# A change to a kernel

A Trainium2 kernel in raw Bass. Each change is traced through the code before it is run; then its result is given, and at the end why.

## The inputs

From the reference program:

~~~python
D_MODEL = 1024
BATCH = 1
SEQ = 256
DEPTH = 2
HEAD_DIM = 64
N_Q_HEADS = 8
N_KV_HEADS = 2
GROUP = N_Q_HEADS // N_KV_HEADS
WINDOW = 128
ATTN_BLOCK = WINDOW
Q_WIDTH = N_Q_HEADS * HEAD_DIM
KV_WIDTH = N_KV_HEADS * HEAD_DIM
NUM_BUCKETS = 32
MAX_DISTANCE = 128
CONV_CHANNELS = D_MODEL // 2
CONV_WIDTH = 31
EVEN_IN = Q_WIDTH + 2 * KV_WIDTH + 2 * CONV_CHANNELS
EVEN_CAT = Q_WIDTH + CONV_CHANNELS
LRU_WIDTH = D_MODEL
LRU_HEADS = 8
LRU_BLOCK = LRU_WIDTH // LRU_HEADS
LRU_CONV_WIDTH = 4
RG_LRU_C = 8.0
D_FF = 2816
RMS_EPS = 1e-6
LN_EPS = 1e-5
NEG_INF = -1e30
N_EVEN = (DEPTH + 1) // 2
N_ODD = DEPTH // 2
CHUNK = 64
Q_BLOCK = 128
SB_HEADS = 4
MLA_HEADS = 8
MLA_Q_RANK = 256
MLA_KV_RANK = 128
MLA_NOPE = 64
MLA_ROPE = 32
MLA_V = 64
ROPE_THETA = 10000.0
CK_HEADS = 4
CK_LEFT_CHUNKS = 8
REL_CLIP = 128
D_SB = SB_HEADS * HEAD_DIM
D_MLA = MLA_HEADS * MLA_V
D_CK = CK_HEADS * HEAD_DIM
D_MIX = D_SB + D_MLA + D_CK
IN_COLS = sum(IN_SIZES)
N_EXPERTS = 8
TOP_K = 2
def setup_inputs(seed=0):
    out = dict(first_inputs(seed))
    for name, value in second_inputs(seed + 1).items():
        if name != "x":
            out[name + "_2"] = value
    return out
def setup_inputs(seed=0):
    import zlib
    import numpy as np
    out = dict(_drawn_inputs(seed))
    spreads = {}
    factors = {'norm_ffn1': 2.808,
     'norm_mix': 2.686,
     'norm_ffn2': 3.775,
     'attn_sinks': 5.114,
     'conv_ln_g': 3.293,
     'conv_ln_b': 3.085,
     'gate_a_b': 8.0,
     'gate_x_b': 8.0,
     'mla_q_norm_2': 3.516,
     'mla_q_qknorm_2': 3.322,
     'mla_k_qknorm_2': 3.283,
     'ck_q_qknorm_2': 3.94,
     'ck_k_qknorm_2': 6.697}
    for name, (base, spread) in spreads.items():
        noise = np.random.default_rng([zlib.crc32(name.encode()), seed]).standard_normal(out[name].shape)
        drawn = base * np.exp(spread * noise) if base else spread * noise
        out[name] = jnp.asarray(drawn.astype(out[name].dtype))
    for name, factor in factors.items():
        out[name] = (out[name] * factor).astype(out[name].dtype)
    return out
~~~

## The kernel

This version passes the check below. Parts that the changes do not touch are left out, as marked.

~~~python
from contextlib import ExitStack, contextmanager
import numpy as np
import concourse.bass as bass
from concourse import mybir
F32 = mybir.dt.float32
F32R = mybir.dt.float32r
I32 = mybir.dt.int32
ALU = mybir.AluOpType
ACT = mybir.ActivationFunctionType
AX = mybir.AxisListType
P = 128
S = 256
NT = S // P
D = 1024
KT = D // P
# ... lines 16 to 23 left out
PIECE = 2048
N_RAW = 3
N_HL = 6
AHEAD = 3
LOOK = 255
# ... lines 29 to 34 stand in the diff
SCORES, PROBT = 11264, 12032
ROWS_AT, REL_AT, ONEHOT_AT, CKROW_AT, REV_AT, CKOUT_AT = 8192, 8576, 8704, 9088, 9472, 9856
INVF_AT, ANG_AT, LAM_AT = 10240, 10304, 10496
E_GP, E_KV, E_SQ, E_STD, E_CONV, E_QT, E_BIAS = 4096, 5240, 6144, 6400, 7168, 8192, 9216
E_DIAG = E_SQ
O_REC, O_GATE, O_XC, O_R, TMP2 = 4096, 6168, 8216, 10264, 12312
M_QTOK, M_KTOK, M_VTOK, M_QKT, M_OT, M_BIAS = 0, 1536, 3072, 4096, 8192, 10240
M_SB = M_OT + 2 * S
M_CK = M_QTOK
STICK_Z, STICK_L = M_QKT + 1024, M_QKT + 2560
M_SQ = M_OT + 2 * S
# ... lines 46 to 50 left out
COLS = {name: sum(n for _, n in COLUMN_SIZES[:i]) for i, (name, _) in enumerate(COLUMN_SIZES)}
# ... lines 52 to 66 left out
        self.q, self.sem, self.own = queue, sem, "own_" + name
        self.seen = {}
        self.it, self.per = None, {}
    def next(self, name, n=1):
        self.seen[name] = self.seen.get(name, 0) + n
        per = self.per.get(name, 0)
        assert self.it is None or per, name
        return self.at(self.seen[name], per)
# ... lines 75 to 77 left out
    def link(self, instruction):
        instruction.then_inc(self.sem[self.own], 1)
        self.q.wait_ge(self.sem[self.own], self.next(self.own))
    @contextmanager
    def loop(self, iterations, per):
        before = dict(self.seen)
# ... lines 84 to 101 left out
    m.hhi = sb("h_hi", KT * S, F32R)[:, :].rearrange("p (k s) -> p k s", k=KT)
    m.hlo = sb("h_lo", KT * S, F32R)[:, :].rearrange("p (k s) -> p k s", k=KT)
# ... lines 104 to 106 left out
    m.ones = sb("ones", P)
# ... lines 108 to 110 left out
    m.small = sb("small", 208)
# ... lines 112 to 115 left out
    m.banks = [ctx.enter_context(nc.psum_tensor(f"bank{i}", [P, 512], F32)) for i in range(8)]
    return m
ARENA = 12800
def take_view(m, at, n, pattern=None, **sizes):
    v = m.arena[:, at:at + n]
    return v if pattern is None else v.rearrange(pattern, **sizes)
def small(m, at, n=1):
    return m.small[:, at:at + n]
SS, STD, RSTD, EPS6, EPS5, CACT, SINK, IDLE = 0, 2, 4, 6, 7, 8, 16, 24
NM, DEN, ES, RDEN, MX = 26, 30, 34, 38, 42
SHC, GSC, LRUC = 48, 56, 64
# ... lines 127 to 129 left out
def gain(m, name, layer):
    at = COLS[name] + layer * 8
# ... lines 132 to 137 left out
def stream(a):
    pieces = []
    def columns(w, c, n=FC, at=0):
        kt = w.shape[0] // P
        src = w.rearrange("(k p) n -> p k n", p=P)[:, :, c:c + n]
        return lambda raw: raw[:, at:at + kt * n].rearrange("p (k n) -> p k n", k=kt), src
    def rows(w, r):
        src = w[r:r + 2 * P, :].rearrange("(k p) n -> p k n", p=P)
        return lambda raw: raw.rearrange("p (k n) -> p k n", k=2), src
    def head_columns(w, h, j):
        src = w.rearrange("(k p) n -> p k n", p=P)[:, :, 64 * h:64 * h + 64]
# ... lines 149 to 182 left out
    for layer in range(2):
# ... lines 184 to 201 left out
    at, out = [0] * N_RAW, []
# ... lines 203 to 206 left out
class Split:
    def __init__(self, eng, m, arrive):
        self.e, self.m, self.arrive, self.n = eng, m, arrive, 0
    def next_hi(self, nc):
# ... lines 211 to 217 left out
        hi = m.whi[:, n % N_HL * PIECE:(n % N_HL + 1) * PIECE]
        nc.scalar.activation(hi, raw, ACT.Copy).then_inc(e.sem["piece_hi"], 1)
        self.n += 1
    def next_lo(self, nc):
# ... lines 222 to 226 left out
        hi = m.whi[:, n % N_HL * PIECE:(n % N_HL + 1) * PIECE]
        lo = m.wlo[:, n % N_HL * PIECE:(n % N_HL + 1) * PIECE]
# ... lines 229 to 265 left out
def pool_program(nc, e, m, a, ada_sums):
# ... lines 267 to 287 left out
    acc, tmp = take_view(m, 2 * D, D), take_view(m, 3 * D, D)
    e.q.wait_ge(e.sem["c_ready"], e.next("c_ready"))
    for layer in range(2):
        w = a["ada_w_2"][layer].rearrange("(k p) n -> p k n", p=P)
        bias = a["ada_b_2"][layer:layer + 1, :]
# ... lines 293 to 308 left out
def load_program(nc, e, m, a, x_in, out_v, consts, pieces, ffn_w):
# ... lines 310 to 350 left out
        def step(pair, s, last=False):
# ... lines 352 to 367 left out
    done = set()
# ... lines 369 to 373 left out
        elif piece[0] not in done:
# ... lines 375 to 383 left out
class Tensor(Engine):
# ... lines 385 to 395 left out
        self.pair = 0
    def mm(self, out, l, r, start=True, stop=True):
        return self.nc.tensor.matmul(out, l, r, start=start, stop=stop)
# ... lines 399 to 412 left out
        at = n % N_HL * PIECE
# ... lines 414 to 434 left out
                        self.q.wait_ge(self.sem["hT_ready"], self.next("hT_ready"))
# ... lines 436 to 488 left out
    def features(self, w, tiles, bank, n=FC, first=False):
# ... lines 490 to 493 left out
                    self.q.wait_ge(self.sem["hT_ready"], self.next("hT_ready"))
# ... lines 495 to 522 left out
    def output(self, value, half, bank):
# ... lines 524 to 526 left out
        if half == 0 and self.pair >= 2:
            self.q.wait_ge(self.sem["outs_taken"], self.pair - 1)
        self.q.wait_ge(self.sem["probT_ready"], self.next("probT_ready"))
        o = bank[64 * half:64 * half + 64, :]
        self.mm(o[:, 0:P], value(0), pt[:, 0:P])
        self.mm(o[:, P:2 * P], value(0), pt[:, P:2 * P], True, False)
        last = self.mm(o[:, P:2 * P], value(1), pt[:, 2 * P:3 * P], False, True)
        if half:
            last.then_inc(self.sem["outs_ready"], 1)
            self.pair += 1
# ... lines 537 to 543 stand in the diff
            q, k, _, _, kind = heads[i]
            if i >= 2:
                if heads[i - 2][4] == "direct":
                    self.q.wait_ge(self.sem["exp_ready"], self.exps + i - 1)
                else:
                    self.taken += 1
                    self.q.wait_ge(self.sem["scores_taken"], self.taken)
            if kind == "band" and heads[i - 1][4] != "band":
                self.q.wait_ge(self.sem["band_ready"], self.next("band_ready"))
            self.scores(q, k, m.banks[i % 2])
        def output(i):
            _, _, value, half, _ = heads[i]
            self.output(value, half, m.banks[4 + (self.pair - pair0) % 2])
        scores(0)
        scores(1)
# ... lines 559 to 565 stand in the diff
                output(i - 1)
        output(len(heads) - 1)
        self.exps += len(heads)
        self.taken += sum(h[4] != "direct" for h in heads[-2:])
    def sums(self, out, operands):
        for i, op in enumerate(operands):
            last = self.mm(out, self.m.ones[:, :], op, i == 0, i == len(operands) - 1)
        return last
# ... lines 574 to 582 left out
    def ada_gain(self):
        m = self.m
        self.q.wait_ge(self.sem["ada_gate_in"], self.next("ada_gate_in", 16))
        for half in range(2):
            bank = self.vbank()
            self.mm(bank[:, :], m.ones[:, :], take_view(m, GATE_IN + half * 512, 512)).then_inc(
                self.sem["vbank_ready"], 1)
def tensor_program(nc, e, m):
    sem = e.sem
# ... lines 592 to 611 left out
    for layer in range(2):
# ... lines 613 to 619 left out
        else:
            w, bank = e.piece(), e.vbank()
            e.q.wait_ge(sem["hT_ready"], e.next("hT_ready", KT))
# ... lines 623 to 628 left out
def even_tensor(e, m):
    sem = e.sem
# ... lines 631 to 647 left out
    heads = []
    for i in range(4):
        for b in range(2):
            rows = slice(64 * b, 64 * b + 64)
            heads.append((qt[rows, i, :], kt[rows, :], lambda t, b=b: v[:, t, 64 * b:64 * b + 64], b, "sink"))
    gp = take_view(m, E_GP, 4 * (TAPS - 1 + S), "p (c s) -> p c s", c=4)
    e.q.wait_ge(sem["conv_in_ready"], e.next("conv_in_ready"))
    at = [0]
    def some_taps(n=8):
        for _ in range(n):
            if at[0] == 2 * TAPS:
                return
            c, j = divmod(at[0], TAPS)
            e.q.wait_ge(sem["diag_ready"], e.next("diag_ready"))
# ... lines 662 to 668 stand in the diff
    e.q.wait_ge(sem["conv_ready"], e.next("conv_ready"))
    e.sums(m.banks[7][:, 0:S], [conv[:, c, :] for c in range(4)]).then_inc(sem["mean_ready"], 1)
    banks = [e.vbank() for _ in range(4)]
    e.q.wait_ge(sem["outs_taken"], e.pair)
    e.out_projection(0, banks)
    e.q.wait_ge(sem["squares_ready"], e.next("squares_ready", 4))
    e.sums(m.banks[6][:, 0:S], [sq[:, c, :] for c in range(4)]).then_inc(sem["var_ready"], 1)
    for i in range(1, 4):
        if i >= 2:
            e.q.wait_ge(sem["cat_ready"], e.next("cat_ready", 2))
        e.out_projection(i, banks)
def odd_tensor(e, m):
    sem = e.sem
# ... lines 682 to 708 left out
    banks = [e.vbank() for _ in range(4)]
    for i in range(4):
        e.q.wait_ge(e.sem["cat_ready"], e.next("cat_ready"))
        e.out_projection(i, banks)
def mix_tensor(e, m, layer):
    sem = e.sem
# ... lines 715 to 731 left out
    sq = take_view(m, SCORES, 3 * S, "p (c s) -> p c s", c=3)
    e.q.wait_ge(sem["squares_ready"], e.next("squares_ready"))
    e.sums(m.banks[6][:, 0:S], [sq[:, 0, :], sq[:, 1, :]])
    e.sums(m.banks[6][:, S:2 * S], [sq[:, 2, :]]).then_inc(sem["var_ready"], 1)
# ... lines 736 to 744 left out
        for half in range(2):
# ... lines 746 to 750 left out
        for half in range(2):
# ... lines 752 to 769 left out
    sq = take_view(m, SCORES, 2 * S, "p (k s) -> p k s", k=2)
    e.q.wait_ge(sem["squares_ready"], e.next("squares_ready"))
    e.sums(m.banks[6][:, 0:S], [sq[:, 0, :], sq[:, 1, :]]).then_inc(sem["var_ready"], 1)
    for i, at in enumerate((M_QTOK, M_KTOK)):
# ... lines 774 to 783 left out
    sq = take_view(m, M_SQ, 4 * S)
    e.q.wait_ge(sem["squares_ready"], e.next("squares_ready"))
    for i in range(2):
        e.mm(m.banks[6 + i][:, :], m.blocks[:, :], sq[:, i * 512:(i + 1) * 512]).then_inc(sem["var_ready"], 1)
# ... lines 788 to 790 left out
    qkt = take_view(m, M_QKT, 8 * 512, "p (h c s) -> p h c s", h=8, c=2)
    v_tok = take_view(m, M_VTOK, NT * 512, "p (t h d) -> p t h d", t=NT, h=8)
    heads = [(qkt[0:98, h, 0, :], qkt[0:98, h, 1, :], lambda t, h=h: v_tok[:, t, h, :], h % 2, "direct")
             for h in range(8)]
    qt, kt, v = (take_view(m, M_CK + 512 * i, 512, "p (i s) -> p i s", i=2) for i in range(3))
    for h in range(4):
# ... lines 797 to 818 stand in the diff
        self.nc, self.m = nc, m
# ... lines 820 to 825 stand in the diff
    def act(self, out, in_, f, bias=0.0, scale=1.0, accum=None):
        return self.nc.scalar.activation(out, in_, f, bias=bias, scale=scale, accum_out=accum)
    def load(self, dst, src):
        return self.nc.scalar.dma_start(dst, src)
    def sqrt_next(self):
        self.act(small(self.m, IDLE), small(self.m, EPS6), ACT.Sqrt).then_inc(self.sem[self.own], 1)
        self.q.wait_ge(self.sem[self.own], self.next(self.own))
    def rms(self, first=False):
        m = self.m
        self.sqrt_next()
        for t in range(NT):
# ... lines 837 to 841 left out
            self.act(small(m, STD + t), small(m, SS + t), ACT.Sqrt, bias=small(m, EPS6), scale=1.0 / D).then_inc(self.sem["std_ready"], 1)
    def norm(self, gain, shift=False):
        self.rms()
        self.highs(gain, shift)
    def highs(self, gain, shift=False):
        m = self.m
        if shift:
            self.q.wait_ge(self.sem["ada_cols_ready"], self.next("ada_cols_ready"))
        for k in range(KT):
            if k % 2 == 0:
# ... lines 852 to 860 stand in the diff
        if self.j >= 2:
            self.q.wait_ge(self.sem["gu_free"], self.at(self.j - 1, 4))
        self.act(take_view(m, SIL + self.j % 2 * S, S), m.banks[self.j % 4][:, half * S:(half + 1) * S], f).then_inc(self.sem["gate_act"], 1)
        self.j += 1
    def step(self):
        self.hi()
        self.gate(ACT.Silu, 0)
        self.hi()
        self.gate(ACT.Silu, 0)
        self.hi()
    def ffn(self, n, peel=0, between=lambda i: None):
        self.hi()
# ... lines 873 to 891 left out
    def attention(self, kinds, scale=1.0, between=lambda: None):
        m = self.m
        for i, kind in enumerate(kinds):
            p = i % 2
            s = take_view(m, SCORES + p * TOEP, TOEP)
            src = m.banks[p] if kind == "direct" else s
            by = scale if kind == "direct" else 1.0
            between()
            self.q.wait_ge(self.sem["max_ready"], self.next("max_ready"))
            nm, den = small(m, NM + 2 * p, 2), small(m, DEN + 2 * p, 2)
            if kind == "sink":
                hd = i // 2 + 4 * p
                self.link(self.act(small(m, ES + 2 * p, 2), nm, ACT.Exp, bias=small(m, SINK + hd)))
            self.link(self.act(s[:, 0:P], src[:, 0:P], ACT.Exp, bias=nm[:, 0:1], scale=by, accum=den[:, 0:1]))
            self.act(s[:, P:3 * P], src[:, P:3 * P], ACT.Exp, bias=nm[:, 1:2], scale=by, accum=den[:, 1:2]).then_inc(self.sem["exp_ready"], 1)
            if i:
                self.copy_turned(m.banks[2 + (i - 1) % 2])
        self.copy_turned(m.banks[2 + (len(kinds) - 1) % 2])
    def ada_in(self, layer, v, n, at):
        for i in range(n):
            self.load(take_view(self.m, at + i * D, D), self.sums[layer * 6 + v + i]).then_inc(self.sem["ada_gate_in" if n == 1 else "ada_in"], 16)
def broadcast(ap, n):
    return bass.AP(tensor=ap.tensor, offset=ap.offset, ap=[[0, P], [1, n]])
def scalar_program(nc, e, a, consts, ada_sums, toep, toep_copies):
    m = e.m
    e.sums = ada_sums
    for i, names in enumerate(ROW_TILES):
        at = 0
        for name, n in COLUMN_SIZES:
# ... lines 921 to 923 left out
            src = a[name]
# ... lines 925 to 927 left out
            else:
                while len(src.shape) > 2:
                    src = src.rearrange("a b c -> (a b) c")
# ... lines 931 to 981 left out
    for layer in range(2):
# ... lines 983 to 998 left out
def even_scalar(e, m, toep):
# ... lines 1000 to 1007 left out
    at = [0]
# ... lines 1009 to 1021 left out
    sq = take_view(m, E_SQ, 4 * S, "p (c s) -> p c s", c=4)
    e.hi(3)
    e.sqrt_next()
    for c in range(4):
        e.q.wait_ge(e.sem["centred"], e.next("centred"))
        e.act(sq[:, c, :], conv[:, c, :], ACT.Square).then_inc(e.sem["squares_ready"], 1)
    e.q.wait_ge(e.sem["var_ready"], e.next("var_ready"))
    e.act(take_view(m, E_STD, S), m.banks[6][:, 0:S], ACT.Sqrt, bias=small(m, EPS5), scale=1.0 / 512).then_inc(e.sem["std_ready"], 1)
    for c in range(4):
        e.q.wait_ge(e.sem["ln_ready"], e.next("ln_ready"))
        col = lambda name: m.cols[:, COLS[name] + c:COLS[name] + c + 1]
        e.act(conv[:, c, :], conv[:, c, :], ACT.Silu, bias=col("conv_ln_b"), scale=col("conv_ln_g")).then_inc(e.sem["c_act_ready"], 1)
    e.hi()
def odd_scalar(e, m):
# ... lines 1036 to 1038 left out
    for h in range(8):
# ... lines 1040 to 1042 left out
        e.act(gate[:, h * S:(h + 1) * S], bank[:, S:2 * S], ACT.Sigmoid, bias=m.cols[:, COLS["gate_x_b"] + h:COLS["gate_x_b"] + h + 1]).then_inc(e.sem["ri_ready"], 1)
        if h in (1, 3, 5):
            e.hi()
    for h in range(8):
        e.q.wait_ge(e.sem["ix_ready"], e.next("ix_ready"))
        e.link(e.act(i_[:, h, :], r[:, h, :], ACT.Tanh, scale=small(m, LRUC + 8 + h)))
        e.act(r[:, h, :], r[:, h, :], ACT.Exp, scale=small(m, LRUC + h)).then_inc(e.sem["a_ready"], 1)
    e.hi()
    for i in range(4):
        e.q.wait_ge(e.sem["b2_ready"], e.next("b2_ready", 2))
        pair = i_[:, 2 * i:2 * i + 2, :]
        e.act(pair, pair, ACT.Sqrt).then_inc(e.sem["b_ready"], 1)
    for i in range(4):
        e.q.wait_ge(e.sem["gate_mm_ready"], e.next("gate_mm_ready"))
        e.act(gate[:, i * 512:(i + 1) * 512], m.banks[(4, 5, 0, 1)[i]][:, :], ACT.Gelu_apprx_tanh).then_inc(e.sem["gate_ready"], 1)
    e.hi(5)
def mix_scalar(e, m, a, layer, toep, chunk_rows):
# ... lines 1060 to 1066 stand in the diff
    e.act(std[:, S:2 * S], m.banks[6][:, S:2 * S], ACT.Sqrt, bias=small(m, EPS6), scale=1.0 / 128).then_inc(e.sem["std_ready"], 1)
    e.load(take_view(m, M_BIAS, 4 * S, "p (h s) -> p h s", h=4), diagonals(toep, 8 + 4 * layer, 4)).then_inc(e.sem["bias_loaded"], 16)
    z, l = take_view(m, STICK_Z, 4 * TOEP), take_view(m, STICK_L, 4 * TOEP)
    for h in range(4):
        at = slice(h * TOEP, (h + 1) * TOEP)
        e.q.wait_ge(e.sem["z_ready"], e.next("z_ready"))
# ... lines 1073 to 1079 stand in the diff
        e.copy_turned(m.banks[4 + h % 2])
    e.q.wait_ge(e.sem["qk_sums"], e.next("qk_sums"))
    e.act(small(m, RSQ, 32), small(m, SSQ, 32), ACT.Sqrt, bias=small(m, EPS6), scale=1.0 / 96).then_inc(e.sem["std_ready"], 1)
    e.q.wait_ge(e.sem["var_ready"], e.next("var_ready"))
    e.act(take_view(m, SCORES + 2 * S, S), m.banks[6][:, 0:S], ACT.Sqrt, bias=small(m, EPS6), scale=1.0 / 256).then_inc(e.sem["std_ready"], 1)
    qkt = take_view(m, M_QKT, 8 * 512, "p (h c s) -> p h c s", h=8, c=2)
# ... lines 1086 to 1088 left out
            e.q.wait_ge(e.sem["qk_turned"], e.next("qk_turned"))
            e.act(qkt[0:96, 2 * j:2 * j + 2, c, :], m.banks[4 + j % 2][0:96, :].rearrange("p (h s) -> p h s", h=2), ACT.Copy).then_inc(e.sem["qkT_ready"], 1)
    std = take_view(m, M_SQ, 4 * S)
# ... lines 1092 to 1109 stand in the diff
        self.nc, self.m, self.v = nc, m, nc.vector
        self.split = Split(self, m, arrive)
        self.nv = 0
# ... lines 1113 to 1116 left out
        self.pair = 0
    def lo(self, n=1):
        for _ in range(n):
            self.split.next_lo(self.nc)
# ... lines 1121 to 1124 left out
    def col(self, name, i=0):
        return self.m.cols[:, COLS[name] + i:COLS[name] + i + 1]
    def tt(self, out, a, b, op):
        return self.v.tensor_tensor(out, a, b, op)
    def ts(self, out, a, s1, op, s2=None, op2=None):
        return self.v.tensor_scalar(out, a, s1, s2, op, op2) if op2 is not None else self.v.tensor_scalar(out, a, s1, None, op)
    def stt(self, out, a, s, b, op, op2):
        return self.v.scalar_tensor_tensor(out=out, in0=a, scalar=s, in1=b, op0=op, op1=op2)
    def normed(self, gain=None):
        m = self.m
        for t in range(NT):
            self.q.wait_ge(self.sem["std_ready"], self.next("std_ready"))
            self.link(self.v.reciprocal(small(m, RSTD + t), small(m, STD + t)))
            if gain is None:
                self.ts(take_view(m, XN + t * D, D), m.x[:, t, :], small(m, RSTD + t), ALU.mult).then_inc(self.sem["xn_ready"], 1)
            else:
                self.stt(m.x[:, t, :], m.x[:, t, :], small(m, RSTD + t), gain, ALU.mult, ALU.mult).then_inc(self.sem["x_ready"], 1)
        if gain is not None:
            self.q.wait_ge(self.sem["x_ready"], self.next("x_ready", NT))
    def norm(self, gain, shift=False):
        m = self.m
        if shift:
            self.ada_columns(gain)
            gain = m.small[:, GSC:GSC + 8]
        self.normed()
# ... lines 1150 to 1169 stand in the diff
        return ins
    def ada_columns(self, gain):
        m = self.m
        bank = self.vb()
        self.link(self.v.tensor_copy(m.small[:, SHC:SHC + 8], bank[:, 0:8]))
        self.stt(m.small[:, GSC:GSC + 8], bank[:, 8:16], 1.0, gain, ALU.add, ALU.mult).then_inc(self.sem["vbank_free"], 1)
        self.q.wait_ge(self.sem["vbank_free"], self.nv)
        self.marker().then_inc(self.sem["ada_cols_ready"], 1)
        self.q.wait_ge(self.sem["ada_cols_ready"], self.next("ada_cols_ready"))
    def act(self):
        m, j = self.m, self.j
        self.q.wait_ge(self.sem["gate_act"], self.next("gate_act"))
        prod = take_view(m, PROD + self.f % 2 * S, S)
        if self.f >= 2:
            self.q.wait_ge(self.sem["act_ready"], self.at(self.f - 1, 4))
        self.tt(prod, take_view(m, SIL + j % 2 * S, S), m.banks[j % 4][:, S:2 * S], ALU.mult).then_inc(self.sem["gu_free"], 1)
        self.q.wait_ge(self.sem["gu_free"], self.at(j + 1, 4))
        fa = self.f % 4
        self.link(self.v.tensor_copy(m.ahi[:, fa, :], prod))
        self.tt(m.alo[:, fa, :], prod, m.ahi[:, fa, :].bitcast(F32), ALU.subtract).then_inc(self.sem["act_ready"], 1)
        self.j += 1
        self.f += 1
    def y_in(self, scale, target, into_x=False):
        m = self.m
        for t in range(NT):
            for half in range(2):
# ... lines 1196 to 1200 left out
                self.stt(dst, m.banks[4 + b][:, :], scale(t), dst, ALU.mult, ALU.add).then_inc(self.sem["y_free"], 1)
# ... lines 1202 to 1205 left out
    def x_done(self):
        self.marker().then_inc(self.sem["x_ready"], 1)
        self.q.wait_ge(self.sem["x_ready"], self.next("x_ready"))
    def ffn(self, n, scale, target, peel=0, between=lambda i: None):
# ... lines 1210 to 1237 left out
    def marker(self):
        return self.v.tensor_copy(small(self.m, MX + 4), small(self.m, EPS6))
    def out_in(self, gain=None):
        m = self.m
        for t in range(NT):
            for half in range(2):
                bank = self.vb()
                dst = m.x[:, t, half * 512:(half + 1) * 512]
                if gain is None:
                    self.tt(dst, bank[:, :], dst, ALU.add).then_inc(self.sem["vbank_free"], 1)
                else:
                    tmp = take_view(m, TMP4 + (2 * t + half) % 2 * 512, 512)
                    self.tt(tmp, bank[:, :], gain[:, half * 512:(half + 1) * 512], ALU.mult).then_inc(self.sem["vbank_free"], 1)
                    self.q.wait_ge(self.sem["vbank_free"], self.nv)
# ... lines 1252 to 1258 stand in the diff
        def maxima(i):
            kind, scale, bias, sink = heads[i]
            p = i % 2
            s = take_view(m, SCORES + p * TOEP, TOEP)
            src = m.banks[p] if kind == "direct" else s
            self.q.wait_ge(self.sem["scores_ready"], self.next("scores_ready"))
            if kind != "direct":
                if i >= 2:
                    self.q.wait_ge(self.sem["probs_turned"], turned0 + i - 1)
                self.link(self.stt(s[:, 0:P], m.banks[p][:, 0:P], scale, bias[:, P:2 * P], ALU.mult, ALU.add))
                self.stt(s[:, P:3 * P], m.banks[p][:, P:3 * P], scale, bias[:, 0:S], ALU.mult, ALU.add).then_inc(self.sem["scores_taken"], 1)
                self.q.wait_ge(self.sem["scores_taken"], self.next("scores_taken"))
            mx, nm = small(m, MX + 2 * p, 2), small(m, NM + 2 * p, 2)
            v.reduce_max(mx[:, 0:1], src[:, 0:P], AX.X).then_inc(self.sem[self.own], 1)
            self.link(v.reduce_max(mx[:, 1:2], src[:, P:3 * P], AX.X))
            self.q.wait_ge(self.sem[self.own], self.next(self.own))
            if kind == "sink":
                self.ts(nm, mx, sink, ALU.max, -1.0, ALU.mult).then_inc(self.sem["max_ready"], 1)
            else:
                self.ts(nm, mx, -scale if kind == "direct" else -1.0, ALU.mult).then_inc(self.sem["max_ready"], 1)
        def normalise(i):
# ... lines 1280 to 1283 left out
            if heads[i][0] == "sink":
                self.link(self.tt(den, den, small(m, ES + 2 * p, 2), ALU.add))
            self.link(v.reciprocal(rden, den))
            self.link(self.ts(s[:, 0:P], s[:, 0:P], rden[:, 0:1], ALU.mult))
            self.ts(s[:, P:3 * P], s[:, P:3 * P], rden[:, 1:2], ALU.mult).then_inc(self.sem["probs_ready"], 1)
        def outputs():
            self.q.wait_ge(self.sem["outs_ready"], self.next("outs_ready"))
            pair = self.pair - pair0
            self.pair += 1
            out(m.banks[4 + pair % 2][:, 0:S], pair)
        maxima(0)
# ... lines 1295 to 1303 stand in the diff
        self.turned += len(heads)
    def stick(self):
# ... lines 1306 to 1310 left out
        self.link(self.stt(l, z, 0.0, l, ALU.max, ALU.add))
        for at in (0, 2 * P):
            self.tt(l[:, :, at:at + P], l[:, :, at:at + P], own, ALU.mult).then_inc(self.sem[self.own], 1)
        self.q.wait_ge(self.sem[self.own], self.next(self.own, 2))
        for h in range(4):
            for lo, hi in ((0, P), (P, 3 * P)):
                x = l[:, h, lo:hi][:, ::-1]
                v.tensor_tensor_scan(x, x, x, 0.0, ALU.add, ALU.bypass).then_inc(self.sem[self.own], 1)
        self.q.wait_ge(self.sem[self.own], self.next(self.own, 8))
        self.link(self.tt(z, z, l, ALU.subtract))
        for at in (0, 2 * P):
            self.tt(z[:, :, at:at + P], z[:, :, at:at + P], own, ALU.mult).then_inc(self.sem["logw_part"], 1)
        self.q.wait_ge(self.sem["logw_part"], self.next("logw_part", 2))
        self.marker().then_inc(self.sem["logw_ready"], 1)
        self.q.wait_ge(self.sem["logw_ready"], self.next("logw_ready"))
    def stick_masked(self):
# ... lines 1327 to 1330 left out
        for at in (0, 2 * P):
            self.tt(z[:, :, at:at + P], z[:, :, at:at + P], own, ALU.mult).then_inc(self.sem[self.own], 1)
        self.q.wait_ge(self.sem[self.own], self.next(self.own, 2))
        self.marker().then_inc(self.sem["probs_ready"], 1)
def vector_program(nc, e):
    m, v = e.m, e.v
    at = 0
# ... lines 1338 to 1353 left out
    def setup(i):
        if i == 0:
            angles(e, m)
        if i == 1:
            e.q.wait_ge(e.sem["ck_loaded"], e.next("ck_loaded", 16))
            ck, rows = take_view(m, CKROW_AT, 257), take_view(m, CKOUT_AT, TOEP)
# ... lines 1360 to 1384 left out
    for layer in range(2):
# ... lines 1386 to 1439 left out
def ada_gain(e, m):
    gain = take_view(m, GAIN_AT, D)
    for half in range(2):
# ... lines 1443 to 1478 left out
def even_vector(e, m):
# ... lines 1480 to 1491 left out
    e.marker().then_inc(e.sem["conv_in_ready"], 1)
    e.q.wait_ge(e.sem["conv_in_ready"], e.next("conv_in_ready"))
    taps = [(j, c) for j in range(TAPS) for c in range(2)]
    at = [0]
    def some_taps(n=4):
        for _ in range(n):
            if at[0] == len(taps):
                return
            j, c = taps[at[0]]
            if at[0] >= 2:
                e.q.wait_ge(e.sem["conv_tap"], at[0] - 1)
            w = e.col("conv_b_w", j * 4 + c)
            if j == 0:
                ins = e.ts(conv[:, c, :], gp[:, c, 0:S], w, ALU.mult, e.col("conv_b_b", c), ALU.add)
            else:
                ins = e.stt(conv[:, c, :], gp[:, c, j:j + S], w, conv[:, c, :], ALU.mult, ALU.add)
            ins.then_inc(e.sem["conv_tap"], 1)
            at[0] += 1
# ... lines 1510 to 1512 left out
    for i in range(2):
        e.lo()
        some_taps(EARLY)
# ... lines 1516 to 1518 left out
    def outs(bank, pair):
        k = pair
        e.link(v.tensor_copy(m.hhi[:, k, :], bank))
        e.tt(m.hlo[:, k, :], bank, m.hhi[:, k, :].bitcast(F32), ALU.subtract).then_inc(e.sem["outs_taken"], 1)
# ... lines 1523 to 1529 stand in the diff
    for c in range(2, 4):
        e.link(e.ts(conv[:, c, :], m.banks[6][:, (c - 2) * S:(c - 1) * S], e.col("conv_b_b", c), ALU.add))
    e.marker().then_inc(e.sem["conv_ready"], 1)
    e.q.wait_ge(e.sem["conv_ready"], e.next("conv_ready"))
    e.q.wait_ge(e.sem["mean_ready"], e.next("mean_ready"))
    for c in range(4):
        e.stt(conv[:, c, :], m.banks[7][:, 0:S], -1.0 / 512, conv[:, c, :], ALU.mult, ALU.add).then_inc(e.sem["centred"], 1)
    e.q.wait_ge(e.sem["centred"], e.next("centred", 4))
    e.lo(3)
    e.q.wait_ge(e.sem["std_ready"], e.next("std_ready"))
# ... lines 1540 to 1543 left out
    for c in range(4):
        e.q.wait_ge(e.sem["c_act_ready"], e.next("c_act_ready"))
        e.halves(m.hhi[:, 4 + c, :], m.hlo[:, 4 + c, :], conv[:, c, :]).then_inc(e.sem["cat_ready"], 1)
    e.lo()
    e.out_in()
def odd_vector(e, m):
# ... lines 1550 to 1555 left out
    done = 0
    for i in range(4):
# ... lines 1558 to 1560 left out
        for j in range(4):
            for h in (2 * i, 2 * i + 1):
# ... lines 1563 to 1565 left out
                else:
                    e.q.wait_ge(e.sem["lru_tap"], done - 1)
# ... lines 1568 to 1573 left out
        pair, at = slice(2 * i, 2 * i + 2), slice(2 * i % 4, 2 * i % 4 + 2)
# ... lines 1575 to 1586 left out
    for h in range(8):
        e.q.wait_ge(e.sem["a_ready"], e.next("a_ready"))
        tmp = take_view(m, TMP2, S)
        e.link(e.tt(tmp, r[:, h, :], r[:, h, :], ALU.mult))
        e.stt(i_[:, h, :], tmp, 1.0, i_[:, h, :], ALU.add, ALU.mult).then_inc(e.sem["b2_ready"], 1)
        e.q.wait_ge(e.sem["b2_ready"], e.next("b2_ready"))
    for i in range(4):
        pair = slice(2 * i, 2 * i + 2)
        e.q.wait_ge(e.sem["b_ready"], e.next("b_ready"))
        e.link(e.tt(xc[:, pair, :], xc[:, pair, :], i_[:, pair, :], ALU.mult))
        for h in (2 * i, 2 * i + 1):
            v.tensor_tensor_scan(i_[:, h, :], r[:, h, :], xc[:, h, :], 0.0, ALU.mult, ALU.add).then_inc(e.sem["scanned"], 1)
# ... lines 1599 to 1602 left out
        e.halves(m.hhi[:, pair, :], m.hlo[:, pair, :], gate[:, pair, :]).then_inc(e.sem["cat_ready"], 1)
# ... lines 1604 to 1606 left out
def mix_vector(e, m, layer):
    v = e.v
    lat = take_view(m, M_QKT, 1024)
    sq = take_view(m, SCORES, 3 * S)
    e.lo()
    v.tensor_copy(lat[:, 0:512], e.vb()[:, :]).then_inc(e.sem["vbank_free"], 1)
    e.lo()
    v.tensor_copy(lat[:, 512:832], e.vb()[:, 0:320]).then_inc(e.sem["vbank_free"], 1)
    e.q.wait_ge(e.sem["vbank_free"], e.nv)
    e.tt(sq, lat[:, 0:768], lat[:, 0:768], ALU.mult).then_inc(e.sem["squares_ready"], 1)
    kpe = lat[:, 768:832].rearrange("p (t f) -> p t f", t=NT)
    cos, sin = m.rope[:, 0, :, :], m.rope[:, 1, :, :]
    tmp = [take_view(m, M_OT + 128 * i, 128) for i in range(4)]
# ... lines 1620 to 1627 stand in the diff
    e.q.wait_ge(e.sem["stick_in"], e.next("stick_in"))
    e.q.wait_ge(e.sem["std_ready"], e.next("std_ready"))
    std = take_view(m, PROBT, 512)
    e.link(v.reciprocal(std, std))
    for i in range(3):
        t = lat[:, i * S:(i + 1) * S]
        gain = e.col("mla_q_norm_2", 2 * layer + i) if i < 2 else e.col("mla_kv_norm_2", layer)
        e.stt(t, t, gain, std[:, (i // 2) * S:(i // 2 + 1) * S], ALU.mult, ALU.mult).then_inc(e.sem["own_vector"], 1)
# ... lines 1636 to 1639 left out
    for i in range(3):
        e.tt(m.alo[:, i, :], lat[:, i * S:(i + 1) * S], m.ahi[:, i, :].bitcast(F32), ALU.subtract).then_inc(e.sem["own_vector"], 1)
    e.q.wait_ge(e.sem["own_vector"], e.next("own_vector", 3))
    e.marker().then_inc(e.sem["latents_ready"], 1)
    e.q.wait_ge(e.sem["latents_ready"], e.next("latents_ready"))
    for h in range(4):
        e.q.wait_ge(e.sem["scores_ready"], e.next("scores_ready"))
        e.ts(take_view(m, STICK_Z + h * TOEP, TOEP), m.banks[(4, 5, 7, 6)[h]][:, 0:TOEP], 0.125, ALU.mult).then_inc(e.sem["z_ready"], 1)
    e.q.wait_ge(e.sem["z_ready"], e.next("z_ready", 4))
    q_tok = take_view(m, M_QTOK, NT * 768, "p (t h d) -> p t h d", t=NT, h=8)
    k_tok = take_view(m, M_KTOK, NT * 768, "p (t h d) -> p t h d", t=NT, h=8)
    v_tok = take_view(m, M_VTOK, NT * 512, "p (t h d) -> p t h d", t=NT, h=8)
    for t in range(NT):
# ... lines 1653 to 1659 stand in the diff
            hs = slice(4 * half, 4 * half + 4)
            v.tensor_copy(k_tok[:, t, hs, 0:64], kv[:, :, 0:64]).then_inc(e.sem["own_vector"], 1)
            v.tensor_copy(v_tok[:, t, hs, :], kv[:, :, 64:128]).then_inc(e.sem["vbank_free"], 1)
# ... lines 1663 to 1667 left out
    e.lo()
    for t in range(NT):
        tmp8 = [x[:, 0:128].rearrange("p (h f) -> p h f", h=8) for x in tmp]
# ... lines 1671 to 1674 left out
    heads = [take_view(m, at, 1536, "p (h d) -> p h d", d=96) for at in (M_QTOK, M_KTOK)]
    for pair in range(2):
        e.q.wait_ge(e.sem["outs_ready"], e.next("outs_ready"))
        v.tensor_copy(take_view(m, M_OT + pair * S, S), m.banks[6 + pair][:, 0:S]).then_inc(e.sem["outs_taken"], 1)
    e.pair += 2
    e.turned += 4
    e.q.wait_ge(e.sem["outs_taken"], e.pair)
    sb = take_view(m, M_OT, 2 * S)
    e.tt(take_view(m, SCORES, 2 * S), sb, sb, ALU.mult).then_inc(e.sem["squares_ready"], 1)
    for i, at in enumerate((M_QTOK, M_KTOK)):
# ... lines 1685 to 1687 left out
    e.marker().then_inc(e.sem["qk_sums"], 1)
# ... lines 1689 to 1691 left out
    e.q.wait_ge(e.sem["std_ready"], e.next("std_ready"))
    e.link(v.reciprocal(small(m, RSQ, 32), small(m, RSQ, 32)))
    for i in range(2):
        e.tt(heads[i], heads[i], small(m, RSQ + 16 * i, 16).unsqueeze(2).to_broadcast([P, 16, 96]), ALU.mult).then_inc(e.sem["normed_qk"], 1)
    e.q.wait_ge(e.sem["normed_qk"], e.next("normed_qk", 2))
    e.q.wait_ge(e.sem["std_ready"], e.next("std_ready"))
    std = take_view(m, SCORES + 2 * S, S)
    e.link(v.reciprocal(std, std))
    for k in range(2):
        t = take_view(m, M_OT + k * S, S)
        e.stt(t, t, e.col("group_out_norm_2", 8 * layer + k), std, ALU.mult, ALU.mult).then_inc(e.sem["own_vector"], 1)
# ... lines 1703 to 1708 left out
    ck = take_view(m, M_CK, 1024)
    e.tt(take_view(m, M_SQ, 1024), ck, ck, ALU.mult).then_inc(e.sem["squares_ready"], 1)
    e.q.wait_ge(e.sem["bias_loaded"], e.next("bias_loaded", 16))
    bias = take_view(m, M_BIAS, 4 * S, "p (h s) -> p h s", h=4)
# ... lines 1713 to 1750 stand in the diff
def rope(e, x1, x2, cos, sin, tmp):
    e.link(e.tt(tmp[0], x1, cos, ALU.mult))
    e.link(e.tt(tmp[1], x2, sin, ALU.mult))
    e.link(e.tt(tmp[2], x2, cos, ALU.mult))
    e.link(e.tt(tmp[3], x1, sin, ALU.mult))
    e.link(e.tt(x1, tmp[0], tmp[1], ALU.subtract))
    e.link(e.tt(x2, tmp[2], tmp[3], ALU.add))
# ... lines 1758 to 1793 left out
~~~

## The check

Each version is built for the chip and then run in the instruction-level simulator with its race detector on. The run must end, and the outputs must be finite and agree with the reference within bounds. A version can fail by a data race, a semaphore race, a deadlock, NaN or inf, wrong values, a read of memory that it has not written, or a refusal by the build. The simulator fills memory that was never written with NaN and refuses most reads of bytes that still belong to an earlier tile.

## Change 1, to the kernel above

~~~diff
--- before.py
+++ after.py
@@ -29,6 +29,7 @@
 TOEP = 384
 XN = 4096
 SIL, PROD, YACC, GATES = 6144, 6656, 7168, 9216
+SHIFTED, N_SHIFTED = 11264, 6
 TMP4 = 6144
 MOD, GATE_IN, GAIN_AT, TMP = 1536, 10240, 11264, 12288
 ROUTE = 11264
@@ -537,7 +538,7 @@
     def scores(self, q, k, bank):
         self.mm(bank[:, 0:P], q[:, 0:P], k[:, 0:P])
         self.mm(bank[:, P:3 * P], q[:, P:2 * P], k[:, :]).then_inc(self.sem["scores_ready"], 1)
-    def attention(self, heads, between=lambda: None):
+    def attention(self, heads, between=lambda i: None):
         m = self.m
         pair0 = self.pair
         def scores(i):
@@ -559,7 +560,7 @@
         for i in range(len(heads)):
             if i + 2 < len(heads):
                 scores(i + 2)
-            between()
+            between(i)
             self.q.wait_ge(self.sem["probs_ready"], self.next("probs_ready"))
             self.turn(take_view(m, SCORES + i % 2 * TOEP, TOEP), m.banks[2 + i % 2])
             if i:
@@ -662,7 +663,7 @@
             e.mm(m.banks[6][:, c * S:(c + 1) * S], take_view(m, E_DIAG + at[0] % N_DIAG * P, P), gp[:, 2 + c, j:j + S],
                  j == 0, j == TAPS - 1).then_inc(sem["diag_used"], 1)
             at[0] += 1
-    e.attention(heads, some_taps)
+    e.attention(heads, lambda i: some_taps())
     some_taps(2 * TAPS)
     conv = take_view(m, E_CONV, 4 * S, "p (c s) -> p c s", c=4)
     sq = take_view(m, E_SQ, 4 * S, "p (c s) -> p c s", c=4)
@@ -797,22 +798,26 @@
         rows = slice(64 * (h % 2), 64 * (h % 2) + 64)
         heads.append((qt[rows, h // 2, :], kt[rows, h // 2, :], lambda t, h=h: v[:, t, 64 * h:64 * h + 64],
                       h % 2, "band"))
-    e.attention(heads)
+    sq = take_view(m, M_QKT, 6 * S, "p (k s) -> p k s", k=6)
+    def latent_sums(i):
+        if i == len(heads) - 1:
+            e.q.wait_ge(sem["squares_ready"], e.next("squares_ready"))
+            e.sums(m.banks[6][:, 0:S], [sq[:, k, :] for k in range(4)]).then_inc(sem["var_ready"], 1)
+    e.attention(heads, latent_sums)
     banks = [e.vbank() for _ in range(4)]
     e.q.wait_ge(sem["cat_ready"], e.next("cat_ready", 2))
     e.out_projection(0, banks)
-    sq = take_view(m, M_QKT, 6 * S, "p (k s) -> p k s", k=6)
     e.q.wait_ge(sem["squares_ready"], e.next("squares_ready"))
-    e.sums(m.banks[6][:, 0:S], [sq[:, k, :] for k in range(4)])
-    e.sums(m.banks[6][:, S:2 * S], [sq[:, k, :] for k in (4, 5)]).then_inc(sem["var_ready"], 1)
-    e.q.wait_ge(sem["ada_gate_in"], e.next("ada_gate_in", 16))
-    e.q.wait_ge(sem["outs_taken"], e.pair)
-    for half in range(2):
-        e.mm(m.banks[4 + half][:, :], m.ones[:, :], take_view(m, GATE_IN + half * 512, 512)).then_inc(
-            sem["gain_mm_ready"], 1)
+    e.sums(m.banks[7][:, 0:S], [sq[:, k, :] for k in (4, 5)]).then_inc(sem["var_ready"], 1)
     for i in range(1, 4):
         e.q.wait_ge(sem["cat_ready"], e.next("cat_ready", 2))
         e.out_projection(i, banks)
+        if i == 1:
+            e.q.wait_ge(sem["ada_gate_in"], e.next("ada_gate_in", 16))
+            e.q.wait_ge(sem["outs_taken"], e.pair)
+            for half in range(2):
+                e.mm(m.banks[4 + half][:, :], m.ones[:, :], take_view(m, GATE_IN + half * 512, 512)).then_inc(
+                    sem["gain_mm_ready"], 1)
 class Scalar(Engine):
     def __init__(self, nc, queue, sems, m, arrive):
         super().__init__(queue, sems, "scalar")
@@ -820,6 +825,7 @@
         self.split = Split(self, m, arrive)
         self.j = 0
         self.turned = 0
+        self.norms = 0
     def hi(self, n=1):
         for _ in range(n):
             self.split.next_hi(self.nc)
@@ -852,9 +858,12 @@
                 self.q.wait_ge(self.sem["xnT_ready"], self.next("xnT_ready"))
             src = m.banks[4 + k // 2][:, k % 2 * S:(k % 2 + 1) * S]
             if shift:
-                self.act(m.hhi[:, k, :], src, ACT.Identity, bias=small(m, SHC + k), scale=small(m, GSC + k)).then_inc(self.sem["h_hi_ready"], 1)
+                if k >= N_SHIFTED:
+                    self.q.wait_ge(self.sem["hT_ready"], KT * self.norms + k - N_SHIFTED + 1)
+                self.act(take_view(m, SHIFTED + k % N_SHIFTED * S, S), src, ACT.Identity, bias=small(m, SHC + k), scale=small(m, GSC + k)).then_inc(self.sem["h_hi_ready"], 1)
             else:
                 self.act(m.hhi[:, k, :], src, ACT.Copy, scale=gain[:, k:k + 1]).then_inc(self.sem["h_hi_ready"], 1)
+        self.norms += 1
     def gate(self, f, half):
         m = self.m
         self.q.wait_ge(self.sem["gu_ready"], self.next("gu_ready"))
@@ -1060,7 +1069,7 @@
     gains = m.qkgain
     e.load(gains[:, 0, :], broadcast(a["mla_q_qknorm_2"][layer:layer + 1, :], 96)).then_inc(e.sem["qk_gain"], 16)
     e.load(gains[:, 1, :], broadcast(a["mla_k_qknorm_2"][layer:layer + 1, :], 96)).then_inc(e.sem["qk_gain"], 16)
-    e.hi(4)
+    e.hi(7)
     std = take_view(m, PROBT, 512)
     e.q.wait_ge(e.sem["var_ready"], e.next("var_ready"))
     e.link(e.act(std[:, 0:S], m.banks[6][:, 0:S], ACT.Sqrt, bias=small(m, EPS6), scale=1.0 / 256))
@@ -1073,7 +1082,7 @@
         e.link(e.act(l[:, at], z[:, at], ACT.Abs))
     e.link(e.act(l, l, ACT.Exp, scale=-1.0))
     e.act(l, l, ACT.Ln, bias=1.0).then_inc(e.sem["log1p_ready"], 1)
-    e.hi(3)
+    e.hi()
     e.q.wait_ge(e.sem["logw_ready"], e.next("logw_ready"))
     e.act(z, z, ACT.Exp).then_inc(e.sem["exp_ready"], 1)
     for h in range(4):
@@ -1092,18 +1101,18 @@
     for i in range(2):
         e.q.wait_ge(e.sem["var_ready"], e.next("var_ready"))
         e.act(std[:, i * 512:(i + 1) * 512], m.banks[6 + i][:, :], ACT.Sqrt, bias=small(m, EPS6), scale=1.0 / 64).then_inc(e.sem["std_ready"], 1)
-    e.hi(3)
+    e.hi(2)
     e.attention(["direct"] * 8 + ["band"] * 4, float(96 ** -0.5))
     e.ada_in(layer, 2, 1, GATE_IN)
     e.ada_in(layer, 3, 2, MOD)
-    std = take_view(m, M_QTOK, 2 * S)
-    e.q.wait_ge(e.sem["var_ready"], e.next("var_ready"))
-    e.link(e.act(std[:, 0:S], m.banks[6][:, 0:S], ACT.Sqrt, bias=small(m, EPS6), scale=1.0 / 512))
-    e.act(std[:, S:2 * S], m.banks[6][:, S:2 * S], ACT.Sqrt, bias=small(m, EPS6), scale=1.0 / 256).then_inc(e.sem["std_ready"], 1)
+    for g, n in enumerate((512, 256)):
+        e.q.wait_ge(e.sem["var_ready"], e.next("var_ready"))
+        e.act(take_view(m, M_QTOK + g * S, S), m.banks[6 + g][:, 0:S], ACT.Sqrt, bias=small(m, EPS6), scale=1.0 / n).then_inc(e.sem["std_ready"], 1)
+    e.hi(2)
     for half in range(2):
         e.q.wait_ge(e.sem["gain_mm_ready"], e.next("gain_mm_ready"))
         e.act(take_view(m, GAIN_AT + half * 512, 512), m.banks[4 + half][:, :], ACT.Copy).then_inc(e.sem["gain_ready"], 1)
-    e.hi(4)
+    e.hi(2)
 class Vector(Engine):
     def __init__(self, nc, queue, sems, m, arrive):
         super().__init__(queue, sems, "vector")
@@ -1150,20 +1159,19 @@
         self.lows(gain, shift)
     def lows(self, gain, shift=False):
         m = self.m
-        for k in range(KT):
-            if k % 2 == 0:
-                self.q.wait_ge(self.sem["h_hi_ready"], self.next("h_hi_ready", 2))
-            g, src = gain[:, k:k + 1], m.banks[4 + k // 2][:, k % 2 * S:(k % 2 + 1) * S]
+        for k in range(0, KT, 2):
+            self.q.wait_ge(self.sem["h_hi_ready"], self.next("h_hi_ready", 2))
             if shift:
-                tmp = take_view(m, TMP + k % 2 * S, S)
-                if k >= 2:
-                    self.q.wait_ge(self.sem["hT_ready"], self.next("hT_ready"))
-                self.link(self.ts(tmp, src, g, ALU.mult, small(m, SHC + k), ALU.add))
-                self.tt(m.hlo[:, k, :], tmp, m.hhi[:, k, :].bitcast(F32), ALU.subtract).then_inc(self.sem["hT_ready"], 1)
+                at = SHIFTED + k % N_SHIFTED * S
+                src = take_view(m, at, 2 * S, "p (k s) -> p k s", k=2)
+                self.link(self.v.tensor_copy(m.hhi[:, k:k + 2, :], src))
+                for i in range(2):
+                    self.tt(m.hlo[:, k + i, :], src[:, i, :], m.hhi[:, k + i, :].bitcast(F32), ALU.subtract).then_inc(self.sem["hT_ready"], 1)
             else:
-                self.stt(m.hlo[:, k, :], src, g, m.hhi[:, k, :].bitcast(F32), ALU.mult, ALU.subtract).then_inc(self.sem["hT_ready"], 1)
-        n = 2 if shift else KT
-        self.q.wait_ge(self.sem["hT_ready"], self.next("hT_ready", n))
+                for i in range(2):
+                    src = m.banks[4 + k // 2][:, i * S:(i + 1) * S]
+                    self.stt(m.hlo[:, k + i, :], src, gain[:, k + i:k + i + 1], m.hhi[:, k + i, :].bitcast(F32), ALU.mult, ALU.subtract).then_inc(self.sem["hT_ready"], 1)
+        self.q.wait_ge(self.sem["hT_ready"], self.next("hT_ready", KT))
     def halves(self, hi, lo, src):
         self.link(self.v.tensor_copy(hi, src))
         ins = self.tt(lo, src, hi.bitcast(F32), ALU.subtract)
@@ -1252,7 +1260,7 @@
                     self.link(self.tt(dst, tmp, dst, ALU.add))
             self.q.wait_ge(self.sem["vbank_free"], self.nv)
             self.x_done()
-    def attention(self, heads, out, fill=lambda i: None):
+    def attention(self, heads, out, fill=lambda i, half: None):
         m, v = self.m, self.v
         pair0 = self.pair
         turned0 = self.turned
@@ -1295,9 +1303,9 @@
         for i in range(len(heads)):
             if i + 1 < len(heads):
                 maxima(i + 1)
-            fill(i)
+            fill(i, 0)
             normalise(i)
-            fill(i)
+            fill(i, 1)
             if i % 2 == 1 and i > 1:
                 outputs()
         outputs()
@@ -1523,7 +1531,7 @@
         e.q.wait_ge(e.sem["outs_taken"], e.pair)
     bias = take_view(m, E_BIAS, 8 * S, "p (h s) -> p h s", h=8)
     e.attention([("sink", 0.125, bias[:, h, :], small(m, SINK + h)) for h in (0, 4, 1, 5, 2, 6, 3, 7)], outs,
-                lambda i: some_taps())
+                lambda i, half: some_taps())
     some_taps(len(taps))
     e.q.wait_ge(e.sem["conv_tap"], len(taps))
     e.q.wait_ge(e.sem["diag_used"], 2 * TAPS)
@@ -1620,8 +1628,7 @@
     small_tmp = [t[:, 0:32].rearrange("p (t f) -> p t f", t=NT) for t in tmp]
     rope(e, kpe[:, :, 0:16], kpe[:, :, 16:32], cos, sin, small_tmp)
     for i in range(3):
-        if i == 1:
-            e.lo(2)
+        e.lo((1, 2, 2)[i])
         v.tensor_copy(take_view(m, M_SB + 512 * i, 512), e.vb()[:, :]).then_inc(e.sem["vbank_free"], 1)
     e.q.wait_ge(e.sem["vbank_free"], e.nv)
     e.marker().then_inc(e.sem["stick_in"], 1)
@@ -1653,7 +1660,6 @@
         for half in range(2):
             v.tensor_copy(q_tok[:, t, 4 * half:4 * half + 4, :],
                           e.vb()[:, 0:384].rearrange("p (h d) -> p h d", h=4)).then_inc(e.sem["vbank_free"], 1)
-    e.lo(2)
     for t in range(NT):
         for half in range(2):
             kv = e.vb()[:, :].rearrange("p (h d) -> p h d", h=4)
@@ -1713,38 +1719,39 @@
     e.link(v.memset(bias[0:64, :, P + 64:2 * P], NEG))
     for k in range(2):
         e.halves(m.hhi[:, k, :], m.hlo[:, k, :], take_view(m, M_OT + k * S, S)).then_inc(e.sem["cat_ready"], 1)
-    def band():
-        for i, name in enumerate(("ck_q_qknorm_2", "ck_k_qknorm_2")):
-            s, t = take_view(m, M_SQ + i * 512, 512), ck[:, i * 512:(i + 1) * 512]
-            e.q.wait_ge(e.sem["std_ready"], e.next("std_ready"))
-            e.link(v.reciprocal(s, s))
-            e.link(e.stt(t, t, e.col(name, layer), s, ALU.mult, ALU.mult))
-        e.marker().then_inc(e.sem["band_ready"], 1)
-        e.q.wait_ge(e.sem["band_ready"], e.next("band_ready"))
-    done = set()
-    def fill(i):
-        if i == 0 and not done:
-            done.add("band")
-            band()
-        elif i >= 3 and len(e.ahead) and i % 2:
-            e.lo(e.ahead.pop())
+    def band(i):
+        s, t = take_view(m, M_SQ + i * 512, 512), ck[:, i * 512:(i + 1) * 512]
+        e.q.wait_ge(e.sem["std_ready"], e.next("std_ready"))
+        e.link(v.reciprocal(s, s))
+        e.link(e.stt(t, t, e.col(("ck_q_qknorm_2", "ck_k_qknorm_2")[i], layer), s, ALU.mult, ALU.mult))
+        if i == 1:
+            e.marker().then_inc(e.sem["band_ready"], 1)
+            e.q.wait_ge(e.sem["band_ready"], e.next("band_ready"))
+    mla = take_view(m, M_OT + 2 * S, 4 * S)
+    def fill(i, half):
+        if half == 0:
+            return
+        if i in (1, 3):
+            band(i // 2)
+        elif i in (4, 7):
+            e.lo()
+        elif i == 10:
+            e.tt(take_view(m, M_QKT, 4 * S), mla, mla, ALU.mult).then_inc(e.sem["squares_ready"], 1)
     def outs(bank, pair):
         v.tensor_copy(take_view(m, M_OT + (2 + pair) * S, S), bank).then_inc(e.sem["outs_taken"], 1)
         e.q.wait_ge(e.sem["outs_taken"], e.pair)
-    e.ahead = [1, 1, 1]
     e.attention([("direct", float(96 ** -0.5), None, None)] * 8 +
                 [("band", 0.125, bias[:, h, :], None) for h in range(4)], outs, fill)
     ot = take_view(m, M_OT, 8 * S, "p (k s) -> p k s", k=8)
-    others = take_view(m, M_OT + 2 * S, 6 * S)
-    e.tt(take_view(m, M_QKT, 6 * S), others, others, ALU.mult).then_inc(e.sem["squares_ready"], 1)
-    e.q.wait_ge(e.sem["std_ready"], e.next("std_ready"))
-    std = take_view(m, M_QTOK, 2 * S)
-    e.link(v.reciprocal(std, std))
-    for k in range(2, 8):
-        g = 0 if k < 6 else 1
-        e.link(e.stt(ot[:, k, :], ot[:, k, :], e.col("group_out_norm_2", 8 * layer + k), std[:, g * S:(g + 1) * S],
-                     ALU.mult, ALU.mult))
-        e.halves(m.hhi[:, k, :], m.hlo[:, k, :], ot[:, k, :]).then_inc(e.sem["cat_ready"], 1)
+    ck = take_view(m, M_OT + 6 * S, 2 * S)
+    e.tt(take_view(m, M_QKT + 4 * S, 2 * S), ck, ck, ALU.mult).then_inc(e.sem["squares_ready"], 1)
+    for g, tiles in enumerate((range(2, 6), range(6, 8))):
+        std = take_view(m, M_QTOK + g * S, S)
+        e.q.wait_ge(e.sem["std_ready"], e.next("std_ready"))
+        e.link(v.reciprocal(std, std))
+        for k in tiles:
+            e.link(e.stt(ot[:, k, :], ot[:, k, :], e.col("group_out_norm_2", 8 * layer + k), std, ALU.mult, ALU.mult))
+            e.halves(m.hhi[:, k, :], m.hlo[:, k, :], ot[:, k, :]).then_inc(e.sem["cat_ready"], 1)
     e.lo(4)
     e.q.wait_ge(e.sem["gain_ready"], e.next("gain_ready", 2))
     e.out_in(take_view(m, GAIN_AT, D))
~~~

### Trace

1. Hunks in diff order.
- Constants: `SHIFTED, N_SHIFTED = 11264, 6`, arena columns 11264..12800.
- Tensor `attention`: the hook is now called as `between(i)`; the even mixer adapts with a lambda.
- `mix_tensor`: a group sum into bank 6 moves inside attention at head 11. The second sum goes to bank 7. The gain matmuls (banks 4, 5) move after `out_projection(1)`.
- Scalar `highs`: the shifted result goes to the arena ring, with a wait on `hT_ready` and a counter `norms`.
- `mix_scalar`: `hi` counts move; two separate Sqrt steps use `var_ready` and `std_ready`.
- Vector `lows`: it copies the ring to `hhi` in pairs, then forms `hlo`.
- Vector `attention`: `fill(i, half)`.
- `mix_vector`: `lo` counts move, `band` is split, squares are split, and group norms run in two parts.

2. Ring space and slots. Six tiles of 256 end at 11264+1536 = 12800, equal to `ARENA`. Scalar writes k=0..5 to slots 0..5, then k=6 and 7 to slots 0 and 1. Vector reads k=0 at 11264..11776, k=2 at 11776.., k=4 at 12288..12800, and k=6 at 11264 again. The indices agree.

3. Is slot 0 overwritten too early? For k=6 Scalar waits for `KT*norms + 1`, and for k=7 `KT*norms + 2`. Vector does `self.link(self.v.tensor_copy(...))`, so the pair copy of tiles 0 and 1 has completed before either subtract. The first subtract increments after reading tile 0, the second after reading tile 1. Each wait therefore covers both readers of its slot. `lows` adds eight per call on either branch, and `self.norms += 1` stands outside the branch, so the base is 8 per norm, given that `highs` and `lows` are paired; the calling lines are left out. Vector needs only two `h_hi_ready` increments to start, so k=6 cannot deadlock.

4. Does Tensor see `hhi` ready? `hhi` is now written by Vector. The copy is linked before the `hT_ready` increments, and the visible Tensor reads wait on `hT_ready`. The banks 4..7 are now read only by Scalar in the shifted case, with `h_hi_ready` passing through Vector into `hT_ready`. An F32 to F32R Vector copy is the form that `halves` already uses. Legal.

5. Old contents of 11264..12800 include scores, `PROBT`, `GAIN_AT`, `ROUTE`. Scalar first waits for `ada_cols_ready`, which Vector raises after `out_in` has waited `vbank_free` and `x_done`. Mixer gain reads are thus over. Could an FFN gain live across a shifted norm? `ROUTE` equals `GAIN_AT`, and the routing follows that norm, which argues against it for the routed layer; the call order in lines 1386 to 1439 is left out. No conflict appears in the printed lines.

6. Piece counts. Scalar was 4+3+3+4 = 14 and is 7+1+2+2+2 = 14. Vector was 1+1+2+2+1+3+4 = 14 and is 1+1+(1+2+2)+1+2+4 = 14. Phases also pair up: seven highs and seven lows before the first `std_ready`, then one, two and four.

7. Can the earlier `hi(7)` hang? A raw ring of 3 needs the low of piece n-3; Vector interleaves lows with evacuations and does not need Scalar's std until all seven are done. An hi/lo ring of 6 needs piece n-6 consumed. With a lead of 3 (`AHEAD = 3`, taken as the lead), the seventh high needs mix piece 3, the one feeding `M_SB` copy i=1, and Vector's `e.lo(2)` for i=2 follows that copy. Tensor makes those banks without any std value. The ring-wait lines are left out; under that lead no cycle forms.

8. `band` timing. `band(0)` runs at fill(1,1) and `band(1)` at fill(3,1). Their std data sit at `M_SQ` = 8704..9216 and 9216..9728. These columns are also attention output tiles 2..5. The first `outputs()` occurs at i=3, after `fill(3, 1)`, so pair 0 at 8704 arrives after both bands. Tensor needs `band_ready` at `scores(8)`, in its trip i=6. Vector has passed i=3 by then, and band itself needs only the two std increments issued before Scalar's attention.

9. Early MLA squares. `outputs()` runs at i=3, 5, 7, 9, giving pairs 0..3 before `fill(10, 1)`; each `outs` waits `outs_taken`. So `mla` = M_OT+512..+1536 is written. The product goes to 4096..5120, `qkt` heads 0 and 1, whose score reads finished before their `scores_ready`. No stale or racing access.

10. Does Tensor hang at `latent_sums(11)`? It waits for squares from Vector trip 10. That trip needs scores(11), issued in Tensor trip 9; turned probabilities through head 9, turned in trip 9; and exp(10). Scalar's exp(10) needs only the max and copies of earlier turns. None needs Tensor past between(11). Tensor then turns 11 and does output(10), whose `outs_taken` requirement is pair 3, already taken. It closes.

11. Banks and counts. Bank 6's previous Scalar read ended before the second `std_ready`, which Vector consumed in `band(1)`. Bank 7 likewise. Separate banks mean the second `first_mm` cannot disturb the first sum; the Trainium skill's PSUM page says it clears bits over one 2 KiB bank. Second squares follow pair 5's output, hence follow Tensor's first squares wait.

12. Scalar std at 0..256 and 256..512 overwrites normalised `ck` q. All band scores precede the first `var_ready` on Tensor, and matmuls complete in program order according to the tensor engine page. Values at 1024..1536 remain for output(11). The later rebinding of `ck` happens after both `band` calls, so the closure sees the old view. Vector waits one `std_ready` per group, matching two increments.

13. Gain matmuls after `out_projection(1)`: the waits on `ada_gate_in` and `outs_taken` moved with them. Projection 1 needs `cat_ready` for k=2,3, which needs only std group 0. Piece 11 (lead 3) was split during attention. Scalar's final `hi(2)` needs pieces 9 and 10 consumed, both before gain. Vector's `lo(4)` then completes and `gain_ready` follows. `GAIN_AT` overwrites scores and `PROBT` only after `gain_mm_ready`, behind output(11). No cycle.

14. Forecast: no fault is expected. The riskiest new access is the shifted ring over 11264..12800, closed inside a norm by `KT * self.norms + k - N_SHIFTED + 1` and at its start by `ada_cols_ready`. Residual risk lies in unseen FFN gain order and ring waits.

Verdict before the run: it passes the check (chance of passing: 83 in 100).

### Result

The version passed the check.

## Why change 1 passed

A near version deadlocked:

~~~text
DeadlockException: Deadlock detected!
simulate(): machine quiescent with 23 timeline(s) still parked — deadlock:
  core 0 I-11192: parked on SemWait { wait: SyncWait { sync_type: semaphore, id: 184, ant_name: Some("probs_ready"), wait_mode: sem_ge_imm, wait_value: Some(19), wait_reg: None }, receive_overhead_ns: 29 }
  core 0 I-13375: parked on SemWait { wait: SyncWait { sync_type: semaphore, id: 96, ant_name: Some("barrier_Pool_Activation_PE_DVE_SP_gather"), wait_mode: sem_ge_imm, wait_value: Some(4), wait_reg: None }, receive_overhead_ns: 8 }
[cut]
~~~

From that version to this one:

~~~diff
--- before.py
+++ after.py
@@ -1734,5 +1734,5 @@
         if i in (1, 3):
             band(i // 2)
-        elif i in (4, 6, 8):
+        elif i in (4, 7):
             e.lo()
         elif i == 10:
~~~

The easiest place to break is the split of weight pieces. Vector's `lo` for a piece must not come before Scalar's `hi` for that piece while Scalar depends on Vector.

Before its attention Scalar runs `e.hi(7)`, `e.hi()` and `e.hi(2)`, ten highs. Its next `e.hi(2)` stands after attention. Vector runs eight lows before attention (two, then `e.lo((1, 2, 2)[i])` for five, then one). `elif i in (4, 7):` adds two, making ten, so every low in attention has its high already issued.

The near version had `elif i in (4, 6, 8):`. The low in `fill(8, 1)` is the eleventh. Its high is queued behind Scalar's attention, which waits `max_ready` from Vector, and Vector is held in that low. The cycle rests on code order and on the Trainium skill's PSUM page, which states that ScalarE and VectorE queues are strict FIFO.

The message fits. If only the even mixer's attention precedes the first `mix` layer, `probs_ready` gets 8 from it, then in that layer 1 from `stick_masked` and 9 for heads 0 to 8, hence 18. Tensor's wait for 19 is for head 9, the first normalisation after `fill(8, 1)`. That the parked Vector wait is the one inside `next_lo` is likely; that body is left out and the printed message does not show it.

The trace in hindsight. The forecast was right. Step 6 decided it: 14 highs against 14 lows, and "then one, two and four" places ten of each before attention ends. The final step named the shifted ring as riskiest; the near version broke in the piece split, which step 6 had closed.

Step 13 is false in "`lo(4)` then completes and `gain_ready` follows": Scalar's copies that raise `gain_ready` stand before its last `e.hi(2)`, and the last two of the four lows need those highs. No cycle results either way.

Step 7 and "Piece 11 (lead 3)" in step 13 rest on left-out ring waits and an assumed lead; step 5 rests on the unseen layer order. The pass settles these doubts for the simulator. No run on a chip is shown.

To carry over. When a change moves paired work such as `hi` and `lo` across a phase where the two engines wait on each other, count both sides at each phase boundary, not just in total: where the producer issues none inside the phase and still waits there for the consumer's later work, the consumer inside the phase may not exceed what the producer issued before it.
